# A change to a kernel

A Trainium2 kernel in raw Bass. Each change is traced through the code before it is run; then its result is given, and at the end why.

## The inputs

From the reference program:

~~~python
D_MODEL = 1024
BATCH = 1
SEQ = 128
DEPTH = 2
DEC_BATCH = 1
DEC_SEQ = 512
PAST_LEN = 128
GRID_W = 64
HEAD_DIM = 64
N_GROUPS = 4
GROUP_WIDTH = D_MODEL // N_GROUPS
N_HEADS = GROUP_WIDTH // HEAD_DIM
D_FF = ((8 * D_MODEL // 3 + 255) // 256) * 256
N_MOD = 9
GLA_RANK = 16
GLA_TAU = 16.0
CHUNK = 64
Q_BLOCK = 128
NA_KH = 8
NA_KW = 16
NA_QC = 16
NA_KCB = NA_QC + NA_KW
ROPE_BASE = 10000.0
EPS = 1e-6
SPLIT_SIZES = (GROUP_WIDTH,) * 4 + (2 * GLA_RANK,) + (GROUP_WIDTH,) * 3 + (GROUP_WIDTH,) * 4 + (2 * N_HEADS, 2 * N_HEADS) + (GROUP_WIDTH,) * 4
N_IN = sum(SPLIT_SIZES)
SPLIT_POINTS = tuple(int(s) for s in np.cumsum(SPLIT_SIZES)[:-1])
kernel_name = 'hybrid_diffusion_step'
~~~

The reference program's inputs, by name, type and shape:

~~~text
x_prompt: float32 [1, 128, 1024]
x_sample: float32 [1, 512, 1024]
cache_na_k: float32 [1, 2, 4, 128, 64]
cache_na_v: float32 [1, 2, 4, 128, 64]
state_gla: float32 [1, 2, 2, 4, 64, 64]
state_mlstm_C: float32 [1, 2, 2, 4, 64, 64]
state_mlstm_n: float32 [1, 2, 2, 4, 64]
state_mlstm_m: float32 [1, 2, 2, 4]
state_ret: float32 [1, 2, 2, 4, 64, 64]
c: float32 [1, 1024]
c_ctx: float32 [1024]
w_mod: float32 [2, 1024, 9216]
b_mod: float32 [2, 9216]
norm_w: float32 [2, 6, 1024]
ffn_w1: float32 [2, 2, 1024, 2816]
ffn_w3: float32 [2, 2, 1024, 2816]
ffn_w2: float32 [2, 2, 2816, 1024]
w_in: float32 [2, 1024, 3888]
w_out: float32 [2, 1024, 1024]
gla_w_a2: float32 [2, 2, 16, 256]
gla_b_a: float32 [2, 2, 256]
gla_norm_w: float32 [2, 64]
na_rpb: float32 [2, 4, 15, 31]
mlstm_b_i: float32 [2, 2, 4]
mlstm_b_f: float32 [2, 2, 4]
ret_decay: float32 [2, 2, 4]
ret_norm_w: float32 [2, 64]
~~~

## The kernel

This version passes the check below. Parts that the changes do not touch are left out, as marked.

~~~python
import concourse.bass as bass
from concourse import mybir
from contextlib import ExitStack
FP = mybir.dt.float32
FR = mybir.dt.float32r
ALU = mybir.AluOpType
ACT = mybir.ActivationFunctionType
AXX = mybir.AxisListType.X
P = 128
DM = 1024
KT = DM // P
SEQ, DEC = 128, 512
NTOK = SEQ + DEC
NT = NTOK // P
HALF = NTOK // 2
DEPTH = 2
FF = 2816
FT = FF // P
HD = 64
NH = 4
GW = NH * HD
EPS = 1e-6
BANK = 512
# ... lines 24 to 31 left out
ROWS, GRID_W, WIN = DEC // 64, 64, 16
# ... lines 33 to 63 left out
AFTER = {p[0]: i + 1 for i, p in enumerate(PIECES) if p[0] is not None}
# ... lines 65 to 70 left out
for _name, _w in (("ident", P), ("ones", P), ("rope", NT * 2 * HD), ("namask", HD), ("causal", 2 * P),
                  ("anti", 2 * P), ("block", P), ("blockn", SW), ("diff", 2 * P), ("posrow", 2 * P),
                  ("poscol", 2), ("carry", NTOK), ("pick", 2)):
# ... lines 74 to 78 left out
for _name, _w in (("bmod", 9 * KT), ("normw", 6 * KT), ("ba", 4), ("gb", 1), ("m0", 1), ("rd", 12),
                  ("gnw", HD), ("rnw", HD), ("kc", 2 * P), ("vc", GW)):
# ... lines 81 to 83 left out
def build(nc, I, O):
    ctx = ExitStack()
    with ctx:
# ... lines 87 to 93 left out
        x_flat = sb("xT", KT * NTOK)[:, :]
        xT = x_flat.rearrange("p (k n) -> p k n", k=KT)
        spill = nc.dram_tensor("spill", (P, KT, NTOK), FP, kind="Internal").ap()
# ... lines 97 to 103 left out
        rstd = sb("rstd", NTOK)
# ... lines 105 to 107 left out
        h2 = split_sb("h2", KT * NTOK)[:, :, :].rearrange("p s (k n) -> p s k n", k=KT)
# ... lines 109 to 114 left out
        a2 = nc.alloc_sbuf_tensor_at("hidden", [P, 2, GF_T * NTOK], FR, offset=arena_at)[:, :, :]\
            .rearrange("p s (k n) -> p s k n", k=GF_T)
        ps = ctx.enter_context(nc.psum_tensor("ps", [P, 8 * BANK], FP))
# ... lines 118 to 123 left out
        def area(a, w):
            return arena[:, a:a + w]
        def tiles(ap, n):
            return ap.rearrange("p (t n) -> p t n", t=n)
        sqb = area(2 * GF_T * NTOK, NTOK)
        mrow = area(2 * GF_T * NTOK + NTOK, 256)
        yT = tiles(area(ARENA_W - KT * NTOK, KT * NTOK), KT)
        FM = tiles(area(0, 2560), 4)
        Vc = area(2560, 1300).rearrange("p (t h w) -> p t h w", t=NT, h=NH)
        ktC = [area(3864 + 1280 * z, 1280) for z in range(2)]
        Oc = area(6424, 1280)
        CT = area(7704, 1300).rearrange("p (t h w) -> p t h w", t=NT, h=NH)
        WL = [area(9004 + 512 * i, 512).rearrange("p (a f i) -> p a f i", a=2, f=2) for i in (0, 1)]
        GY = area(10028, NTOK)
        GT = area(10668, 160).rearrange("p (t a r) -> p t a r", t=NT, a=4)
        Asb = [area(10832 + 512 * i, 512).rearrange("p (a f i) -> p a f i", a=2, f=2) for i in (0, 1)]
        Tst = area(11856, 1300).rearrange("p (t f w) -> p t f w", t=NT, f=2)
        Sin = area(13156, 1300).rearrange("p (t f w) -> p t f w", t=NT, f=2)
        wa2 = area(14456, 4 * P)
        cat = [tiles(area(15616 + 1280 * i, 1280), 2) for i in range(3)]
        OT = tiles(area(19456, 1280), NT)
        OTh = area(19456, 1280).rearrange("p (a e) -> p a e", e=HD)
        GX = rstd[:, :]
        GM, GF, GK = area(7704, NTOK), area(8344, NTOK), area(9004, NTOK)
        FMa = tiles(x_flat[:, 0:2560], 4)
        Va, Ga = x_flat[:, 2560:3840], x_flat[:, 3840:5120]
        QA = [area(16896, 1280), area(6424, 1280)]
        KA = [area(18176, 1280), area(7704, 1280)]
        ktA = area(5144, 1280)
        RQK = tiles(area(0, 2560), NT)
        Vd, Gd = area(2560, 1280), area(3864, 1280)
        rot = [area(9004 + 512 * i, 512) for i in (0, 1)]
        Dm = area(18176, 1024).rearrange("p (z a f i) -> p z a f i", z=2, a=2, f=2)
        qdec = area(10288, 512).rearrange("p (z f i) -> p z f i", z=2, f=2)
        FMd = tiles(x_flat[:, 0:2560], 4)
        ktD = x_flat[:, 2560:3840]
        QD = tiles(x_flat[:, 3840:5120], 2)
        qk2 = nc.alloc_sbuf_tensor_at("na_qk", [P, 2, 4 * NTOK], FR, offset=arena_at + 4 * 5144)[:, :, :]\
            .rearrange("p s (f n) -> p s f n", f=4)
        kc2 = nc.alloc_sbuf_tensor_at("na_kc", [P, 2, 2 * P], FR, offset=arena_at + 4 * 14456)[:, :, :]\
            .rearrange("p s (f n) -> p s f n", f=2)
        knew = tiles(area(10288, 2 * P), 2)
# ... lines 166 to 172 stand in the diff
        anti = C("anti").rearrange("p (z i) -> p z i", z=2)
        once = lambda name: ctx.enter_context(nc.semaphore(name))
        cond_loaded, const_loaded, x_loaded = once("cond_loaded"), once("const_loaded"), once("x_loaded")
        rpb_loaded = sem("rpb_loaded")
        wa2_loaded = sem("wa2_loaded")
        first_loaded = [sem(f"first{i}_loaded") for i in range(SLOTS)]
        loaded = [sem(f"slot{i}_loaded") for i in range(SLOTS)]
        pool_hi = sem("pool_hi")
        split_done = sem("split_done")
        mrow_ready = sem("mrow_ready")
        mtr_done = sem("mtr_done")
        turn_begun = sem("turn_begun")
        split_begun = sem("split_begun")
        a_hi = sem("a_hi")
        a_lo = sem("a_lo")
        acc_add = sem("acc_add")
        y_scaled = sem("y_scaled")
        y_norm = sem("y_norm")
# ... lines 191 to 253 left out
        na_s = sem("na_s")
        na_read = sem("na_read")
# ... lines 256 to 259 left out
        na_ptc = sem("na_ptc")
        na_o = sem("na_o")
        na_oc = sem("na_oc")
# ... lines 263 to 271 left out
        use = lambda n: 16 * ((n if n < MOD_U else n - MOD_U) // SLOTS + 1)
# ... lines 273 to 277 left out
        HEADS = [(h // 2, h % 2) for h in range(NH)]
# ... lines 279 to 304 left out
        with nc.Fori(0, DEPTH) as l:
            with nc.Block() as block:
# ... lines 307 to 358 left out
                def _(pool):
                    def split(n, words, i=0, du=2):
# ... lines 361 to 371 left out
                        for q in range(PARTS):
                            at = slice(q * step, (q + 1) * step)
                            nc.gpsimd.tensor_scalar(w[:, 0, at], src[:, at], 1.0, 1.0, ALU.mult, ALU.mult)\
                                .then_inc(pool_hi, 1)
                        for q in range(PARTS):
                            at = slice(q * step, (q + 1) * step)
# ... lines 378 to 404 left out
                def _(pe):
                    mm = pe.matmul
# ... lines 407 to 411 left out
                    def three_pass(out, w, x, first, last):
                        mm(out, w[0], x[0], start=first, stop=False)
                        mm(out, w[0], x[1], start=False, stop=False)
                        return mm(out, w[1], x[0], start=False, stop=last)
                    def mod(n, i=0, du=2):
                        pe.wait_ge(arrival(n), i * (8 * du) + use(n))
                        pe.wait_ge(unit_evac, i * du + (whole(n) + 1))
                        w = tiles(slot_ap(n, SLOT_W), KT)
                        for k in range(KT):
                            strip = slice(k % 4 * 32, k % 4 * 32 + 2)
                            last = mm(ps[strip, half(n):half(n) + 256], cond[:, k, :], w[:, k, :],
                                      start=k < 4, stop=k >= 4)
                        last.then_inc(unit_done, 1)
                    def mod_turn(n, q, i=0):
                        pe.wait_ge(mrow_ready, i + (q + 1))
                        pe.sem_inc(turn_begun, 1)
                        for m in range(2):
                            c = half(n) + BANK + 2 * m
                            last = mm(ps[:, c:c + 2], mrow[:, m * P:(m + 1) * P], C("pick"), start=True, stop=True)
                        last.then_inc(mtr_done, 1)
                    def sums(v, n=None):
                        if n:
                            pe.wait_ge(unit_evac, EV(n - 1))
                        if v and v % 2 == 0:
                            for k in range(KT):
                                pe.wait_ge(sq_ready, KT * v + k + 1)
                                for a in range(2):
                                    last = mm(ps[:, (2 + a) * BANK:(2 + a) * BANK + HALF], ones, yT[:, k, a * HALF:(a + 1) * HALF],
                                              start=k == 0, stop=k == KT - 1)
                        else:
                            pe.wait_ge(acc_add, KT * ((v + 1) // 2 + 1))
                            for a in range(2):
                                last = mm(ps[:, (2 + a) * BANK:(2 + a) * BANK + HALF], ones, rstd[:, a * HALF:(a + 1) * HALF],
# ... lines 445 to 448 left out
                    def feature_major(base, w, x, cols=P, between=None, need=None):
                        nk = w.shape[2]
                        for a in range(2):
                            for k in range(nk):
                                if need and a == 0:
                                    need(k)
                                last = three_pass(ps[0:cols, base + a * BANK:base + a * BANK + HALF],
# ... lines 456 to 461 left out
                    def first_products(s, base, blocks):
                        for k in range(KT):
                            pe.wait_ge(h_ready, KT * s + k + 1)
                            for b, w in enumerate(blocks):
                                for a in range(2):
                                    c = base + (2 * b + a) * BANK
                                    last = three_pass(ps[0:w.shape[3], c:c + HALF], (w[:, 0, k, :], w[:, 1, k, :]),
# ... lines 469 to 527 left out
                    def dense(count):
                        for _ in range(count):
                            p = next(line)
                            n, kind, i, j = PIECES[p]
                            if p >= 2 and BY_DVE[p - 2]:
                                pe.wait_ge(dense_dve, N_DVE[p - 2])
                            elif p >= 2:
                                pe.wait_ge(dense_act, N_ACT[p - 2])
                            if kind == "pre":
                                last = mm(ps[:, BANK_OF(p):BANK_OF(p) + HALF], wa2[64:96, i * P:(i + 1) * P],
                                          GX[64:96, j * HALF:(j + 1) * HALF], start=True, stop=True)
                                last.then_inc(dense_done, 1)
                                continue
                            pe.wait_ge(split_done, SD(n))
                            nk = 6 if n >= U_O1 else KT
                            w = split_ap(n, nk * 256).rearrange("p s (k c) -> p s k c", k=nk)
                            if kind == "feat":
                                for k in range(nk):
                                    last = three_pass(ps[:, BANK_OF(p):BANK_OF(p) + HALF],
                                                      [w[:, v, k, i * P:(i + 1) * P] for v in range(2)],
                                                      [h2[:, v, k, j * HALF:(j + 1) * HALF] for v in range(2)],
                                                      k == 0, k == nk - 1)
                            else:
                                for t in range(i, i + j):
                                    c = BANK_OF(p) + (t - i) * GW
                                    for k in range(KT):
                                        last = three_pass(ps[:, c:c + GW],
                                                          [h2[:, v, k, t * P:(t + 1) * P] for v in range(2)],
                                                          [w[:, v, k, :] for v in range(2)], k == 0, k == KT - 1)
                            last.then_inc(dense_done, 1)
                    def tr(col, src, rows=P):
                        return pe.transpose(ps[:, col:col + rows], src, ident[0:rows, 0:rows])
# ... lines 560 to 566 left out
                    def scan_group(g, z, k2, q2, qi, kt, v, vw):
                        fill = FILL[g, z]
                        for t in range(NT):
                            if t >= 2:
                                pe.wait_ge(t_done, R(g, z, t - 2))
                            for f in range(2):
                                c = (4 + t % 2) * BANK + f * 2 * vw
                                last = mm(ps[:, c:c + 2 * vw], kt[:, t, f * P:(f + 1) * P],
                                          v[:, t, 2 * f * vw:2 * (f + 1) * vw], start=True, stop=True)
                            last.then_inc(u_done, 1)
                        dense(fill[1])
                        def scores(t):
# ... lines 579 to 583 left out
                            if g == G_C:
                                for f, a in HEADS:
                                    row = z * NH + 2 * f + a
                                    c = b + a * BANK + GW + f * P
                                    mm(ps[:, c:c + P], ident[:, row:row + 1].to_broadcast([P, P]),
                                       GY[:, t * P:(t + 1) * P], start=True, stop=True)
                            for f, a in HEADS:
                                rows = slice(a * HD, (a + 1) * HD)
                                c = b + a * BANK + f * P
                                last = mm(ps[:, c:c + P], k2[rows, f, t * P:(t + 1) * P],
                                          q2[rows, f, t * P:(t + 1) * P], start=True, stop=True)
                            last.then_inc(p_done, 1)
                        def output(t):
# ... lines 597 to 607 left out
                            for h, (f, a) in enumerate(HEADS):
                                last = mm(ps[:, o + h * vw:o + (h + 1) * vw], Asb[t % 2][:, a, f, :],
                                          v[:, t, h * vw:(h + 1) * vw], start=h == 0, stop=own,
                                          skip_group_check=True)
                            if t:
                                for f in range(2):
                                    c = o + f * P if g != G_C else (2 * (t % 2) + f) * BANK + GW
                                    s = (Tst if g == G_A else Sin)[:, t, f, 0:2 * vw]
                                    last = mm(ps[:, c:c + 2 * vw], qi[:, f, t * P:(t + 1) * P], s,
# ... lines 617 to 619 left out
                        for t in range(NT):
                            if t + 1 < NT:
                                scores(t + 1)
                            dense(fill[2 + t])
# ... lines 624 to 644 left out
                    dense(11)
# ... lines 646 to 649 left out
                    dense(3)
                    pe.wait_ge(gate_exp, 1)
                    for t in range(NT):
                        for a, rows in enumerate((GX, GF, GM, GK)):
                            tr((t * 4 + a) * 8, rows[0:8, t * P:(t + 1) * P], 8)
                    for z in range(2):
                        for f in range(2):
                            c = BANK + (z * 2 + f) * NT
                            for a in range(2):
                                row = z * NH + 2 * f + a
                                last = mm(ps[a * HD:(a + 1) * HD, c:c + NT],
# ... lines 661 to 663 left out
                    for z in range(2):
                        if z == 0:
                            dense(FILL[G_C, z][0])
                            pe.wait_ge(kt_ready, 2)
                        else:
                            pe.wait_ge(wa2_loaded, 16)
                            dense(FILL[G_C, z][0])
                            pe.wait_ge(ot_done, R(G_C, 0, NT - 1))
                        scan_group(G_C, z, FM[:, 2:4, :], FM[:, 0:2, :], FM[:, 0:2, :], tiles(ktC[z], NT),
                                   Vc.rearrange("p t h w -> p t (h w)"), HD + 1)
                    dense(1)
                    pe.wait_ge(ot_done, R(G_C, 1, NT - 1))
                    concat(1)
                    dense(1)
                    for z in range(2):
                        if z:
                            dense(1)
# ... lines 681 to 684 left out
                        ten_turns(lambda i: tiles(KA[z], 2)[:, i % 2, i // 2 * P:(i // 2 + 1) * P],
                                  akt_done, akt_ready, 3 * z)
                        dense(FILL[G_A, z][0])
                        pe.wait_ge(akt_ready, 3 * z + 3)
                        scan_group(G_A, z, tiles(KA[z], 2), tiles(QA[z], 2), tiles(QA[z], 2),
                                   tiles(ktA, NT), tiles(Va, NT), HD)
                    dense(2)
                    pe.wait_ge(ot_done, R(G_A, 1, NT - 1))
                    concat(2)
                    pe.wait_ge(rot_ready, 1)
                    pe.wait_ge(cat_done, 6)
                    for t in range(NT):
                        if t >= 2:
                            pe.wait_ge(rt_evac, t - 1)
                        for f in range(4):
                            last = tr((2 + t % 2) * BANK + f * P, RQK[:, t, f * P:(f + 1) * P])
                        last.then_inc(rt_done, 1)
                    pe.wait_ge(rt_evac, NT)
                    for z in range(2):
                        if z:
                            pe.wait_ge(ot_done, R(G_D, 0, NT - 1))
                        dense(FILL[G_D, z][0])
                        pe.wait_ge(kt_ready, 2 + z + 1)
                        scan_group(G_D, z, FMd[:, 2:4, :], FMd[:, 0:2, :], QD, tiles(ktD, NT), tiles(Vd, NT), HD)
                    dense(3)
                    pe.wait_ge(ot_done, R(G_D, 1, NT - 1))
# ... lines 711 to 734 stand in the diff
                            pe.wait_ge(na_ptc, b)
# ... lines 736 to 770 stand in the diff
                    w = split_ap(U_O2, SLOT_W).rearrange("p s (k c) -> p s k c", k=2)
                    for m in range(KT):
                        if m >= 4:
                            pe.wait_ge(y_sum, m - 3)
                        for a in range(2):
                            c = (2 * (m % 4) + a) * BANK
                            for k in range(2):
                                last = three_pass(ps[:, c:c + HALF],
                                                  [w[:, v, k, m * P:(m + 1) * P] for v in range(2)],
                                                  [h2[:, v, 6 + k, a * HALF:(a + 1) * HALF] for v in range(2)],
                                                  k == 0, k == 1)
                        last.then_inc(dense_done, 1)
                    pe.wait_ge(y_sum, KT)
                    sums(3, U_FFN[2])
                    sums(4, U_FFN[2])
                    ffn(2, 1)
                    sums(5, U_ALL)
                @block.scalar
                def _(act):
                    def fn(out, in_, f, **kw):
                        return act.activation(out, in_, f, **kw)
                    def ln_exp():
                        act.preload_act_table_set("natural_log_exp_and_others")
                    def norm(v, n0):
                        for k in range(KT):
# ... lines 796 to 808 left out
                            if v % 2:
# ... lines 810 to 812 left out
                                for c, cols in enumerate((slice(0, SEQ), slice(SEQ, NTOK))):
                                    last = fn(yT[:, k, cols], yT[:, k, cols], ACT.Copy,
# ... lines 815 to 821 left out
                    def modulate(s):
                        for k in range(KT):
                            act.wait_ge(hmul_ready, KT * s + k + 1)
                            for c, cols in enumerate((slice(0, SEQ), slice(SEQ, NTOK))):
# ... lines 826 to 828 left out
                    def ffn(s, j):
                        def one(n, i2, f, count, per):
# ... lines 831 to 834 left out
                            fn(f, rstd[:, :], ACT.Copy).then_inc(a_hi, 1)
# ... lines 836 to 839 left out
                        for grp in range(2):
# ... lines 841 to 843 left out
                            if s == 0:
                                with act.Fori(0, GF_T) as i:
                                    one(n + 1, i, hi[:, bass.ds(i * NTOK, NTOK)], c, 1)
                            else:
                                with act.Fori(0, GF_T // 2) as i:
                                    for u in range(2):
                                        one(n + u, i, hi[:, bass.ds(i * (2 * NTOK) + u * NTOK, NTOK)], c + u, 2)
                                one(n + GF_T - 1, 0, a2[:, 0, GF_T - 1, :], c + GF_T - 1, 0)
                    tail = iter(range(len(PIECES)))
                    def drain(count):
                        for _ in range(count):
# ... lines 855 to 857 left out
                            cols = slice(j * HALF, (j + 1) * HALF)
                            src = ps[:, BANK_OF(p):BANK_OF(p) + (HALF if kind != "tok" else j * GW)]
                            if kind == "pre":
                                z, f = i // 2, i % 2
                                b = W("ba")[:, i:i + 1]
                                fn(tiles(KA[z], 2)[:, f, cols], src, ACT.Abs, bias=b)
                                last = fn(tiles(QA[z], 2)[:, f, cols], src, ACT.Identity, bias=b)
                            elif kind == "tok":
                                dst = {U_C + 2: None, U_C + 3: Oc, U_A: Va, U_A + 3: Ga, U_D: RQK[:, :, 0:GW],
                                       U_D + 1: RQK[:, :, GW:2 * GW], U_D + 2: Vd, U_D + 3: Gd, U_B + 2: Vn}[n]
                                if n == U_C + 2:
                                    last = fn(Vc[:, i:i + j, :, 0:HD],
                                              src.rearrange("p (t h e) -> p t h e", t=j, h=NH), ACT.Copy)
                                else:
                                    if len(dst.shape) == 2:
                                        dst = tiles(dst, NT)
                                    last = fn(dst[:, i:i + j, :], tiles(src, j), ACT.Copy,
                                              scale=QSCALE if n == U_D else 1.0)
                            elif n in (U_B, U_B + 1):
                                f = 2 * (n - U_B) + i
                                if n == U_B + 1 and j == 0:
                                    act.wait_ge(qd_ready, 2)
                                    fn(knew[:, i, :], src[:, 0:P], ACT.Copy)
                                fn(qk2[:, 0, f, cols], src, ACT.Copy, scale=QSCALE if n == U_B else 1.0)\
                                    .then_inc(dense_hi, 1)
                                continue
                            else:
# ... lines 885 to 888 left out
                                last = fn(dst, src, ACT.Copy, scale=QSCALE if n in (U_C, U_A + 1) else 1.0)
                            last.then_inc(dense_act, 1)
                    def ten_copies(dst, turned, copied, n):
                        for g, (a, w) in enumerate(((0, 512), (512, 512), (1024, 256))):
                            act.wait_ge(turned, n + g + 1)
                            b = (2 + g % 2) * BANK
                            fn(dst[:, a:a + w], ps[:, b:b + w], ACT.Copy).then_inc(copied, 1)
                    def softplus(buf, n):
                        act.drain()
                        fn(buf, buf, ACT.Exp, scale=-1.0)
                        act.drain()
                        return fn(buf, buf, ACT.Ln, bias=1.0)
                    def head_rstd(c):
                        ln_exp()
                        act.wait_ge(nrm_in, c)
                        fn(small[:, 64:84], small[:, 64:84], ACT.Ln, scale=1.0 / HD, bias=eps)
                        act.drain()
                        fn(small[:, 64:84], small[:, 64:84], ACT.Exp, scale=-0.5).then_inc(nrm_out, 1)
                    def concat(c):
                        ten_copies(cat[c - 1].rearrange("p k n -> p (k n)"), cat_t, cat_done, 3 * (c - 1))
                    def cat_upper(k):
# ... lines 910 to 916 stand in the diff
                        if Z(g, z) > 1:
                            act.wait_ge(o_done, R(g, z, -1))
                        src = I["st_c"][l, z] if g == G_C else I["st_ad"][l, 0 if g == G_A else 1, z]
                        act.dma_start(Sin[:, order(z)[0], :, 0:w], src).then_inc(init_loaded, 16)
                    def state_out(g, z):
                        w = SW if g == G_C else P
                        act.wait_ge(t_done, R(g, z, 0))
                        act.dma_start((O["mc"], O["gla"], O["ret"])[g][l, z], Tst[:, 0, :, 0:w]).then_inc(st_out, 16)
                    def decays(z):
                        act.wait_ge(ad_ready, z + 1)
                        d = small[:, DEC_AT[z]:DEC_AT[z] + 30]
                        fn(QA[z], KA[z], ACT.Exp, scale=1.0 / TAU)
                        fn(KA[z], KA[z], ACT.Exp, scale=-1.0 / TAU)
                        fn(d, d, ACT.Exp, scale=1.0 / TAU).then_inc(ae_ready, 1)
                    eps = small[:, 255:256]
                    act.wait_ge(x_loaded, 16)
                    act.wait_ge(const_loaded, 16)
# ... lines 934 to 948 left out
                    act.dma_start(O["mm"][l], small[0:8, 0:1]).then_inc(m_out, 16)
# ... lines 950 to 955 left out
                    fn(GT.rearrange("p t a r -> p (t a r)"), ps[:, 0:160], ACT.Copy)
                    fn(small[:, 24:44], ps[:, BANK:BANK + 20], ACT.Copy).then_inc(gate_cols, 1)
# ... lines 958 to 985 left out
                    for z in range(2):
# ... lines 987 to 998 left out
                        else:
                            act.wait_ge(lg_ready, 2)
                            for zz in range(2):
                                for h, (f, a) in enumerate(HEADS):
# ... lines 1003 to 1019 left out
                    for t in range(NT):
                        act.wait_ge(rt_done, t + 1)
                        b = (2 + t % 2) * BANK
                        fn(FMd[:, :, t * P:(t + 1) * P], tiles(ps[:, b:b + BANK], 4), ACT.Copy).then_inc(rt_evac, 1)
# ... lines 1024 to 1031 left out
                    fn(Gd, Gd, ACT.Silu).then_inc(act_gate, 1)
                    drain(1)
                    head_rstd(2)
                    drain(2)
                    act.dma_start(rpb, I["rpb"][l]).then_inc(rpb_loaded, 16)
                    act.wait_ge(spilled, 16)
                    act.dma_start(xT, spill).then_inc(reloaded, 16)
                    act.dma_start(O["nak"][l], knew).then_inc(na_out, 16)
                    act.dma_start(O["nav"][l], Vn[:, 0, :]).then_inc(na_out, 16)
                    for k in range(4):
                        cat_upper(k)
                    concat(3)
                    for k in (4, 5):
                        cat_upper(k)
                    ln_exp()
                    def probs(b):
                        n = P if b < NH else NTOK
                        act.wait_ge(na_max, b + 1)
# ... lines 1050 to 1063 stand in the diff
                        turned(b)
                        if b + 2 < NT * NH:
                            probs(b + 2)
                        if b >= NH:
                            drain(1)
                    cat_upper(6)
                    cat_upper(7)
                    act.wait_ge(na_out, 32)
                    norm(3, 0)
                    norm(4, 0)
                    modulate(2)
                    ffn(2, 1)
                    norm(5, U_ALL - KT)
                @block.vector
                def _(dve):
                    V = nc.vector
                    dve.sem_inc(unit_evac, 2)
                    dve.sem_inc(a_lo, 1)
# ... lines 1082 to 1086 left out
                    normw = tiles(W("normw"), 6)
# ... lines 1088 to 1090 left out
                    def mod_cols(n, q, i1=0):
                        dve.wait_ge(mtr_done, i1 + (q + 1))
                        m = i1 * 2 + 2 * q
                        V.tensor_tensor(modS[:, bass.ds(m, 2), :], tiles(ps[:, half(n) + BANK:half(n) + BANK + 4], 2),
# ... lines 1095 to 1115 left out
                    def norm_step(s, k):
                        parts = tuple(enumerate((slice(0, SEQ), slice(SEQ, NTOK))))
# ... lines 1118 to 1145 left out
                    def ffn(s, j):
# ... lines 1147 to 1162 left out
                        y0 = ARENA_W - KT * NTOK
                        for grp in range(2):
# ... lines 1165 to 1167 left out
                            if s == 0:
                                mod_rows(n, 0)
                                with dve.Fori(0, GF_T) as i:
                                    mod_cols(n, q, i)
                                    one(n + 1, i, bass.ds(i * NTOK, NTOK), c, 1)
# ... lines 1173 to 1175 left out
                            else:
                                with dve.Fori(0, GF_T // 2) as i:
                                    for u in range(2):
                                        one(n + u, i, bass.ds(i * (2 * NTOK) + u * NTOK, NTOK), c + u, 2)
                                one(n + GF_T - 1, 0, slice((GF_T - 1) * NTOK, GF_T * NTOK), c + GF_T - 1, 0)
# ... lines 1181 to 1185 left out
                            with dve.Fori(0, KT // 2 - 1) as i:
                                for u in range(2):
                                    down(n + 2 + u, i, arena[:, bass.ds(i * (2 * NTOK) + (y0 + (2 + u) * NTOK), NTOK)],
# ... lines 1189 to 1193 left out
                    def lows(count):
                        for _ in range(count):
# ... lines 1196 to 1198 left out
                            cols = slice(j * HALF, (j + 1) * HALF)
                            dve.wait_ge(dense_hi, N_DVE[p])
                            V.scalar_tensor_tensor(qk2[:, 1, f, cols], ps[:, BANK_OF(p):BANK_OF(p) + HALF],
                                                   QSCALE if n == U_B else 1.0, qk2[:, 0, f, cols].bitcast(FP),
                                                   ALU.mult, ALU.subtract).then_inc(dense_dve, 1)
                    def scan_group(g, z, bmask, decay, between=None):
                        def attention(t):
# ... lines 1206 to 1213 left out
                            if g == G_C:
                                for f, a in HEADS:
# ... lines 1216 to 1229 left out
                        def output(t):
                            dve.wait_ge(o_done, R(g, z, t))
                            o = (4 + t % 2) * BANK
                            if g == G_C:
                                out = tiles(ps[:, o:o + 2 * SW], NH)
                                if t == 0:
                                    V.tensor_copy(CT[:, t], out).then_inc(ot_done, 1)
                                else:
                                    b = 2 * (t % 2) * BANK
                                    inter = tiles(ps[:, b:b + 2 * BANK], 2)[:, :, GW:GW + SW]
# ... lines 1240 to 1246 left out
                            elif z == 0:
                                V.tensor_copy(OT[:, t, :], ps[:, o:o + GW]).then_inc(ot_done, 1)
                            else:
                                V.tensor_tensor(OT[:, t, :], OT[:, t, :], ps[:, o:o + GW], ALU.add)\
# ... lines 1251 to 1254 left out
                        for t in range(NT):
                            dve.wait_ge(u_done, R(g, z, t))
                            c = (4 + t % 2) * BANK
                            u = tiles(ps[:, c:c + 2 * w], 2)
# ... lines 1259 to 1293 left out
                    def cat_lower(k):
                        dve.wait_ge(cat_hi, k + 1)
                        V.tensor_tensor(h2[:, 1, k, :], cat[k // 2][:, k % 2, :], h2[:, 0, k, :].bitcast(FP),
# ... lines 1297 to 1320 left out
                    Tq = area(11856, 1280).rearrange("p (a e) -> p a e", e=HD)
# ... lines 1322 to 1357 left out
                    V.memset(area(2560, 1300), 1.0)
# ... lines 1359 to 1369 left out
                    for z, rows in ((1, slice(0, 8)), (0, slice(0, 4))):
                        for cols, init in (((0, SEQ), 0.0), ((SEQ, NTOK), m0[rows, :])):
                            s = slice(*cols) if z == 0 else slice(cols[1] - 1, cols[0] - 1 if cols[0] else None, -1)
                            V.tensor_tensor_scan(out=GM[rows, s], data0=GY[rows, s], data1=GX[rows, s], initial=init,
                                                 op0=ALU.add, op1=ALU.max)
                        s = slice(None) if z == 0 else slice(None, None, -1)
                        V.tensor_tensor_scan(out=GF[rows, s], data0=carry[rows, :], data1=GY[rows, s], initial=0.0,
# ... lines 1377 to 1392 left out
                    V.tensor_tensor(tiles(GF[0:8, :], NT), tiles(GY[0:8, :], NT),
                                    mprev.unsqueeze(2).to_broadcast([8, NT, P]), ALU.add)
                    V.tensor_tensor(tiles(GK[0:8, :], NT), tiles(GX[0:8, :], NT),
# ... lines 1396 to 1398 left out
                    keys = ps[:, 2 * BANK:2 * BANK + 1280].rearrange("p (t h e) -> p t h e", t=NT, h=NH)
                    for z in range(2):
                        V.tensor_tensor(ktC[z].rearrange("p (t h e) -> p t h e", t=NT, h=NH), keys,
                                        GT[:, :, 3, z * NH:(z + 1) * NH].unsqueeze(3).to_broadcast([P, NT, NH, HD]),
                                        ALU.mult).then_inc(kt_ready, 1)
                    def log_decay(z, part):
                        s = slice(None) if z == 0 else slice(None, None, -1)
# ... lines 1406 to 1408 left out
                        elif part in (1, 2):
                            dve.drain()
                            V.tensor_tensor_scan(out=tiles(QA[z], 2)[:, part - 1, s], data0=carry,
                                                 data1=tiles(KA[z], 2)[:, part - 1, s], initial=0.0,
                                                 op0=ALU.mult, op1=ALU.add)
                        else:
                            dve.drain()
                            b3 = tiles(QA[z], 2 * NT)
                            mid, end = (b3[:, :, 63], b3[:, :, P - 1]) if z == 0 else (b3[:, :, 64], b3[:, :, 0])
                            V.tensor_tensor(tiles(KA[z], 2 * NT), b3, mid.unsqueeze(2).to_broadcast([P, 2 * NT, P]),
# ... lines 1419 to 1423 left out
                    for z in range(2):
# ... lines 1425 to 1430 left out
                        dt = tiles(d, NT)
# ... lines 1432 to 1447 left out
                    V.tensor_tensor(OT, OT, tiles(Oc, NT), ALU.mult).then_inc(fin_ready, 1)
# ... lines 1449 to 1451 left out
                    def rotate(t):
                        if t == 0:
                            dve.wait_ge(dense_act, N_ACT[AFTER[U_D + 1] - 1])
                        x8 = tiles(RQK[:, t, :], 2 * NH)
                        x5 = RQK[:, t, :].rearrange("p (h a b e) -> p h a b e", h=2 * NH, a=2, b=2)
# ... lines 1457 to 1464 left out
                        last = V.tensor_tensor(RQK[:, t, :], RQK[:, t, :], rot[t % 2], ALU.add)
# ... lines 1466 to 1489 left out
                    kc = tiles(W("kc"), 2)
                    dve.wait_ge(dec_ready, 1)
                    for z in range(2):
                        if z:
                            dve.wait_ge(o_done, R(G_D, 0, NT - 1))
                        V.tensor_tensor(ktD.rearrange("p (t h e) -> p t h e", t=NT, h=NH),
                                        RQK[:, :, GW:2 * GW].rearrange("p t (h e) -> p t h e", h=NH),
# ... lines 1497 to 1502 left out
                        V.tensor_tensor(QD.rearrange("p f (t i) -> p f t i", t=NT),
                                        FMd[:, 0:2, :].rearrange("p f (t i) -> p f t i", t=NT),
                                        qdec[:, z].unsqueeze(2).to_broadcast([P, 2, NT, P]), ALU.mult)\
                            .then_inc(qd_ready, 1)
                        scan_group(G_D, z, C("block"), lambda f, t: small[:, 168 + 2 * z + f:169 + 2 * z + f],
                                   lambda t: lows(1) if t else None)
                    V.tensor_copy(kc2[:, 0], kc)
                    dve.drain()
                    V.tensor_tensor(kc2[:, 1], kc, kc2[:, 0].bitcast(FP), ALU.subtract)
                    head_norm(2, W("rnw"), Gd, True)
                    for k in range(4):
                        cat_lower(k)
                    dve.drain()
                    def na_in(b):
                        t, h = b // NH, b % NH
                        c = (h % 2) * BANK
                        s = SB[b % 2]
# ... lines 1520 to 1532 stand in the diff
                                        negate=True).then_inc(na_max, 1)
                    def na_norm(b):
                        sb, n = SB[b % 2], P if b < NH else NTOK
                        dve.wait_ge(na_e, b + 1)
                        V.reciprocal(small[:, 220 + b:221 + b], small[:, 200 + b:201 + b])
# ... lines 1538 to 1559 stand in the diff
                            r3 = rpb.rearrange("p (m c) -> p m c", c=HD)
                            V.tensor_tensor(r3, r3, C("namask").unsqueeze(1).to_broadcast([P, 14 * NH, HD]), ALU.add)
                            dve.drain()
                    cat_lower(6)
                    cat_lower(7)
                    for m in range(KT):
                        dve.wait_ge(dense_done, len(PIECES) + m + 1)
                        V.tensor_tensor(halves(yT[:, m, :]), halves(yT[:, m, :]), acc(2 * (m % 4) * BANK), ALU.add)\
                            .then_inc(y_sum, 1)
                        if m >= 2:
                            add_square(3, m - 2)
                    for k in (KT - 2, KT - 1):
                        add_square(3, k)
                    dve.wait_ge(reloaded, 16)
                    norm_out(1)
                    norm_in(2)
                    ffn(2, 1)
                    norm_out(2)
# ... lines 1578 to 1586 left out
def constants():
# ... lines 1588 to 1590 left out
        at, w = CONSTS[name]
# ... lines 1592 to 1595 left out
    tok = np.arange(DEC)
# ... lines 1597 to 1615 left out
    put("carry", np.broadcast_to(np.arange(NTOK) % P != 0, (P, NTOK)))
    return c
def lay_out(v):
    import numpy as np
    f = np.float32
    def blocks(w, cols):
        n = w.shape[-1] // cols
# ... lines 1623 to 1626 left out
    d["x"] = np.ascontiguousarray(x.T.reshape(KT, P, NTOK).transpose(1, 0, 2))
# ... lines 1628 to 1634 left out
    sizes = [GW] * 4 + [32] + [GW] * 7 + [8, 8] + [GW] * 4
    at = np.concatenate([[0], np.cumsum(sizes)])
# ... lines 1637 to 1644 left out
    wo = v["w_out"].reshape(DEPTH, 4, GW, DM)[:, [2, 0, 3, 1]].reshape(DEPTH, KT, P, DM)
# ... lines 1646 to 1666 left out
    part("vc")[:] = v["cache_na_v"][0].transpose(0, 2, 1, 3).reshape(DEPTH, P, GW)
# ... lines 1668 to 1670 left out
    for h in range(NH):
        fa, a = h // 2, h % 2
        rows, cols = slice(a * HD, (a + 1) * HD), slice(a * HD, (a + 1) * HD)
        st[:, 0, :, rows, fa, cols] = v["state_gla"][0, :, :, h]
        st[:, 1, :, rows, fa, cols] = v["state_ret"][0, :, :, h]
        sc[:, :, rows, fa, a * (HD + 1):a * (HD + 1) + HD] = v["state_mlstm_C"][0, :, :, h]
        sc[:, :, rows, fa, a * (HD + 1) + HD] = v["state_mlstm_n"][0, :, :, h]
# ... lines 1678 to 1683 left out
OUTS = {"y": (P, KT, NTOK), "nak": (DEPTH, P, 2, P), "nav": (DEPTH, P, GW), "gla": (DEPTH, 2, P, 2, P),
        "ret": (DEPTH, 2, P, 2, P), "mc": (DEPTH, 2, P, 2, SW), "mm": (DEPTH, 8, 1)}
def kernel(**inputs):
# ... lines 1687 to 1691 left out
    I = {k: nc.dram_tensor("in_" + k, a.shape, FP, kind="ExternalInput").ap() for k, a in arrays.items()}
# ... lines 1693 to 1696 left out
    y = o["y"].transpose(2, 1, 0).reshape(NTOK, DM)
# ... lines 1698 to 1702 left out
    mm = o["mm"][:, :, 0].reshape(1, DEPTH, 2, NH)
    return (np.ascontiguousarray(y[:SEQ])[None], np.ascontiguousarray(y[SEQ:])[None],
            np.ascontiguousarray(nak), np.ascontiguousarray(nav),
            heads(o["gla"], HD, 0, HD), heads(o["mc"], HD + 1, 0, HD), heads(o["mc"], HD + 1, HD, HD + 1)[..., 0],
            np.ascontiguousarray(mm), heads(o["ret"], HD, 0, HD))
~~~

## The check

Each version is built for the chip and then run in the instruction-level simulator with its race detector on. The run must end, and the outputs must be finite and agree with the reference within bounds. A version can fail by a data race, a semaphore race, a deadlock, NaN or inf, wrong values, a read of memory that it has not written, or a refusal by the build. The simulator fills memory that was never written with NaN and refuses most reads of bytes that still belong to an earlier tile.

## Change 1, to the kernel above

~~~diff
--- before.py
+++ after.py
@@ -166,7 +166,7 @@
         Vn = RQK[:, :, 0:GW]
         SB = [area(2560 + NTOK * i, NTOK) for i in (0, 1)]
         cat.append(tiles(area(3864, 1280), 2))
-        PT = area(14968, NTOK)
+        PT = [tiles(area(14968, NTOK), NT), RQK[:, :, GW:GW + P]]
         rpb = area(10832, NH * 14 * HD)
         ident, ones = C("ident"), C("ones")
         causal = C("causal").rearrange("p (z i) -> p z i", z=2)
@@ -711,24 +711,25 @@
                     concat(3)
                     vc = W("vc")
                     vb = Vn
-                    def na_scores(b):
-                        t, h = b // NH, b % NH
-                        f, a = HEADS[h]
-                        if b >= 2:
-                            pe.wait_ge(na_read, b - 1)
-                        if b >= 3:
-                            pe.wait_ge(na_oc, b - 2)
-                        rows = slice(a * HD, (a + 1) * HD)
-                        c = a * BANK
-                        q = [qk2[rows, p, f, t * P:(t + 1) * P] for p in range(2)]
-                        def keys(c, k):
-                            return three_pass(ps[:, c:c + k[0].shape[-1]], q, k, True, True)
+                    def na_scores(pair):
+                        t, f = pair // 2, pair % 2
+                        if pair:
+                            pe.wait_ge(na_read, 2 * pair)
+                        def keys(columns, source, k):
+                            for i, j in ((0, 0), (0, 1), (1, 0)):
+                                for a in range(2):
+                                    rows = slice(a * HD, (a + 1) * HD)
+                                    c = columns[a]
+                                    last = mm(ps[:, c:c + k.stop - k.start], qk2[rows, i, f, t * P:(t + 1) * P],
+                                              source[rows, j, k], start=(i, j) == (0, 0), stop=i == 1)
+                                    if (i == 1) and (t == 0 or source is not key):
+                                        last.then_inc(na_s, 1)
+                        key = qk2[:, :, 2 + f, :]
                         if t == 0:
-                            last = keys(c, [qk2[rows, p, 2 + f, 0:P] for p in range(2)])
+                            keys((0, BANK), key, slice(0, P))
                         else:
-                            keys(c, [qk2[rows, p, 2 + f, P:NTOK] for p in range(2)])
-                            last = keys((4 + a) * BANK, [kc2[rows, p, f, :] for p in range(2)])
-                        last.then_inc(na_s, 1)
+                            keys((0, BANK), key, slice(P, NTOK))
+                            keys((4 * BANK, 4 * BANK + P), kc2[:, :, f, :], slice(0, P))
                     def na_turn(b):
                         pe.wait_ge(na_n, b + 1)
                         if b:
@@ -736,35 +737,36 @@
                         for j in range(1 if b < NH else NT):
                             last = tr(2 * BANK + j * P, SB[b % 2][:, j * P:(j + 1) * P])
                         last.then_inc(na_pt, 1)
-                    def na_values(b):
-                        t, h = b // NH, b % NH
+                    def na_values(pair):
+                        t, f = pair // 2, pair % 2
                         n = 1 if t == 0 else NT
-                        pe.wait_ge(na_ptc, b + 1)
-                        if b >= 2:
-                            pe.wait_ge(na_oc, b - 1)
-                        if b + 1 < NT * NH:
-                            pe.wait_ge(na_read, b + 2)
-                        o = (5 - b % 2) * BANK + GW
-                        rows = slice(h % 2 * HD, (h % 2 + 1) * HD)
+                        pe.wait_ge(na_ptc, 2 * pair + 2)
+                        if pair:
+                            pe.wait_ge(na_oc, pair)
                         for j in range(n):
                             v = vb[:, 0, :] if t == 0 else vb[:, 1 + j, :] if j < NT - 1 else vc
-                            last = mm(ps[rows, o:o + P], v[:, h * HD:(h + 1) * HD], PT[:, j * P:(j + 1) * P],
-                                      start=j == 0, stop=j == n - 1)
-                        last.then_inc(na_o, 1)
+                            for a in range(2):
+                                h = 2 * f + a
+                                last = mm(ps[a * HD:(a + 1) * HD, 5 * BANK:5 * BANK + P], v[:, h * HD:(h + 1) * HD],
+                                          PT[a][:, j, :], start=j == 0, stop=j == n - 1)
+                                if j == n - 1:
+                                    last.then_inc(na_o, 1)
                     pe.wait_ge(dense_dve, N_DVE[-1])
                     na_scores(0)
-                    na_scores(1)
                     pe.wait_ge(dense_act, N_ACT[AFTER[U_B + 2] - 1])
                     pe.wait_ge(cat_done, 9)
-                    for b in range(NT * NH):
-                        na_turn(b)
-                        if b + 2 < NT * NH:
-                            na_scores(b + 2)
-                        if b == NH:
+                    for pair in range(NT * 2):
+                        na_turn(2 * pair)
+                        if pair + 1 < NT * 2:
+                            na_scores(pair + 1)
+                        if pair == 2:
                             pe.wait_ge(cat_split, 6)
-                        if b >= NH:
+                        if pair >= 2:
                             dense(1)
-                        na_values(b)
+                        na_turn(2 * pair + 1)
+                        if pair >= 2:
+                            dense(1)
+                        na_values(pair)
                     pe.wait_ge(split_done, SD(U_O2))
                     pe.wait_ge(cat_split, KT)
                     pe.wait_ge(dense_act, N_ACT[-1])
@@ -910,7 +912,7 @@
                         if k < 6:
                             act.wait_ge(cat_done, 3 * (k // 2 + 1))
                         else:
-                            act.wait_ge(na_oc, NT * NH)
+                            act.wait_ge(na_oc, NT * 2)
                         fn(h2[:, 0, k, :], cat[k // 2][:, k % 2, :], ACT.Copy).then_inc(cat_hi, 1)
                     def state_in(g, z):
                         w = SW if g == G_C else P
@@ -1050,14 +1052,11 @@
                         fn(SB[b % 2][:, 0:n], SB[b % 2][:, 0:n], ACT.Exp, bias=small[:, 176 + b:177 + b],
                            accum_out=small[:, 200 + b:201 + b]).then_inc(na_e, 1)
                     def turned(b):
-                        n = P if b < NH else NTOK
+                        n = 1 if b < NH else NT
                         act.wait_ge(na_pt, b + 1)
-                        if b:
-                            act.wait_ge(na_o, b)
-                        for a in range(0, n, BANK):
-                            w = min(BANK, n - a)
-                            last = fn(PT[:, a:a + w], ps[:, 2 * BANK + a:2 * BANK + a + w], ACT.Copy)
-                        last.then_inc(na_ptc, 1)
+                        if b >= 2:
+                            act.wait_ge(na_o, 2 * (b // 2))
+                        fn(PT[b % 2][:, 0:n, :], tiles(ps[:, 2 * BANK:2 * BANK + n * P], n), ACT.Copy).then_inc(na_ptc, 1)
                     probs(0)
                     probs(1)
                     for b in range(NT * NH):
@@ -1520,13 +1519,14 @@
                         dve.wait_ge(na_s, b + 1)
                         if b >= 2:
                             dve.wait_ge(na_pt, b - 1)
+                        d = 4 * BANK + h % 2 * P
                         if t == 0:
                             V.tensor_copy(s[:, 0:P], ps[:, c:c + P]).then_inc(na_read, 1)
                             n = P
                         else:
                             m = (h * 14 + 6 - 2 * (t - 1)) * HD
                             V.tensor_tensor(s[:, 0:DEC], ps[:, c:c + DEC], rpb[:, m:m + DEC], ALU.add)
-                            V.tensor_copy(s[:, DEC:NTOK], ps[:, c + 4 * BANK:c + 4 * BANK + P]).then_inc(na_read, 1)
+                            V.tensor_copy(s[:, DEC:NTOK], ps[:, d:d + P]).then_inc(na_read, 1)
                             n = NTOK
                         dve.drain()
                         V.tensor_reduce(out=small[:, 176 + b:177 + b], in_=s[:, 0:n], op=ALU.max, axis=AXX,
@@ -1538,22 +1538,21 @@
                         dve.drain()
                         V.tensor_scalar(sb[:, 0:n], sb[:, 0:n], small[:, 220 + b:221 + b], None, ALU.mult)\
                             .then_inc(na_n, 1)
-                    def na_outp(b):
-                        t, h = b // NH, b % NH
-                        rows = slice(h % 2 * HD, (h % 2 + 1) * HD)
-                        dve.wait_ge(na_o, b + 1)
-                        o = (5 - b % 2) * BANK + GW
-                        V.tensor_copy(cat[3][rows, h // 2, t * P:(t + 1) * P], ps[rows, o:o + P]).then_inc(na_oc, 1)
+                    def na_outp(pair):
+                        t, f = pair // 2, pair % 2
+                        dve.wait_ge(na_o, 2 * pair + 2)
+                        V.tensor_copy(cat[3][:, f, t * P:(t + 1) * P], ps[:, 5 * BANK:5 * BANK + P]).then_inc(na_oc, 1)
                     na_in(0)
                     na_in(1)
                     na_norm(0)
-                    for b in range(NT * NH):
-                        if b + 1 < NT * NH:
-                            na_norm(b + 1)
-                        if b + 2 < NT * NH:
-                            na_in(b + 2)
-                        na_outp(b)
-                        if b == 1:
+                    for pair in range(NT * 2):
+                        na_norm(2 * pair + 1)
+                        if pair + 1 < NT * 2:
+                            na_in(2 * pair + 2)
+                            na_in(2 * pair + 3)
+                            na_norm(2 * pair + 2)
+                        na_outp(pair)
+                        if pair == 0:
                             cat_lower(4)
                             cat_lower(5)
                             dve.wait_ge(rpb_loaded, 16)
~~~

### Trace

1. The hunks in order.
- `PT` becomes two tiles: the old 640 columns at 14968, and `RQK[:, :, GW:GW + P]`.
- `na_scores` goes from one head to a pair. It touches banks 0, 1 and 4 (formerly 4 and 5), `na_s`, and waits on `na_read`. The `na_oc` wait goes.
- `na_values` goes from a head to a pair: bank 5 columns 0..127, `na_o` twice, waits on `na_ptc` and `na_oc`.
- The PE main loop runs 10 pairs, with two turns and up to two `dense(1)` each.
- `cat_upper` waits for `na_oc` 10 instead of 20.
- `turned` writes `PT[b % 2]` in one ScalarE copy and waits on `na_o` from b = 2.
- `na_in` reads the cached scores at `4 * BANK + h % 2 * P`.
- `na_outp` copies 128 partitions per pair, and the VectorE loop is regrouped by pairs.

2. New tile space. `PT[0]` covers 14968..15608; `kc2` ends at 14456 + 512 = 14968 and `cat[0]` starts at 15616, so it is clear. `RQK` has 512 columns per token tile: `Vn` takes 0..255, `PT[1]` takes 256..383. Does an old use of 256..511 remain live? Its last printed reader is the `ktD` multiply in the VectorE z loop, done before the `kc2` copies and `na_in(0)`. `turned(1)` follows `na_pt` 2, which follows `na_n` from VectorE after `na_in`. That chain orders it. The first read of `PT[1]` comes after `na_ptc` 2, and only the j < n blocks are read that were written.

3. The one-instruction ScalarE copy. For t ≥ 1 it reads 640 fp32 columns from 2*BANK, crossing from bank 2 into bank 3. The Trainium skill (Advanced Engine Details and Errata) says one instruction may read several PSUM banks on trn2. The shapes are [P, 5, P] on both sides. The operand is legal.

4. Counts of `na_s`. For t = 0 the increment falls on (1,0), once for each a: two per pair. For t ≥ 1 the `key` call is excluded by `source is not key` and the `kc2` call gives two. Pairs 0 to 9 give 20 in all, and `na_in(19)` waits for 20. The totals agree.

5. Could the regrouping deadlock? Take pair 2. PE `na_turn(4)` needs `na_n` 5, given by `na_norm(4)` at the end of VectorE's pair 1. `na_scores(3)` needs `na_read` 6, given by `na_in(5)`, also in pair 1. VectorE then does `na_norm(5)`, `na_in(6)` (`na_s` 7, `na_pt` 5), and `na_in(7)`, which needs `na_pt` 6 from `na_turn(5)`; that needs `na_n` 6, already given by `na_norm(5)`. ScalarE `turned(4)` needs `na_o` 4 from pair 1's values; `turned(5)` also needs only 4. `na_values(2)` needs `na_ptc` 6 and `na_oc` 2. No cycle appears in the printed waits. The omitted parts of `drain` limit this to what is printed. The last pair skips the extra `na_in` calls, and `na_oc` ends at 10, matching `cat_upper`.

6. Reuse of score banks. `na_scores(pair)` waits for `na_read` 2*pair, so both heads of the previous pair have been read out of banks 0, 1 and 4. The removed `na_oc` wait protected the sharing of banks 4 and 5 between scores and values; values now sit in bank 5 alone. That closes.

7. Values in bank 5. For t ≥ 1 the matmuls alternate a = 0 (partitions 0..63) and a = 1 (64..127), each starting at j = 0. Does the second start clear the first's bits? The Trainium skill's PSUM page makes the zero region the bank times the quadrants written: quadrants 0-1 against 2-3. The two groups are separate. VectorE waits for both increments, `2 * pair + 2`, before reading. This place is sound.

8. Scores in banks 0 and 1. `keys((0, BANK), key, ...)` alternates a, but each head has its own bank. Bank 0 receives (0,0) with start, then (0,1) and (1,0) accumulating; bank 1 likewise. Sound.

9. Cached-key scores, first at pair 2 (t = 1, f = 0): `keys((4 * BANK, 4 * BANK + P), kc2[:, :, f, :], slice(0, P))`. Both heads go to bank 4, columns 0..127 and 128..255, all 128 output partitions each. By hand:
- i,j = 0,0, a = 0: start True, hi·hi written to 0..127, bits set.
- i,j = 0,0, a = 1: start True. Does this touch head 0? The zero region is the whole 2 KiB bank over all four quadrants, so the bits of columns 0..127 are cleared while the data stay. Columns 128..255 are written.
- i,j = 0,1, a = 0: start False, bits clear, so hi·lo **overwrites** hi·hi.
- i,j = 0,1, a = 1: bits set, adds.
- i,j = 1,0: both add.
Head a = 1 gets the full sum. Head a = 0 keeps only the two small correction products; its leading product is lost. The old code ran three passes to completion in `(4 + a) * BANK`, so the case did not arise.

10. Does the loss reach an output? `V.tensor_copy(s[:, DEC:NTOK], ps[:, d:d + P])` puts those scores directly into the softmax for the even heads h = 0 and 2, for t = 1..4 at both layers. Scores against 128 cached keys collapse to nearly zero, so probabilities over 640 columns change, then `cat[3]`, the output product and `y`. The result is finite, with errors of the order of the attention itself.

11. Other hazards in bank 4. `last.then_inc(na_s, 1)` for a = 0 comes before the a = 1 matmul into the same bank. `na_in(4)` waits for `na_s` 5, not 6, then reads bank 0 and afterwards bank 4 columns 0..127, while the last matmul into columns 128..255 has no wait against it. On hardware that is a possible bank conflict; the bytes are disjoint, and the 512-column read of bank 0 comes first, so overlap in time is unlikely. Also, a = 0 and a = 1 use rows 0..63 and 64..127, two row tiles writing one bank; the PSUM page warns that this can collide too. Both are possible rather than certain at the check.

12. Weighing. The cleared written-bits in bank 4 give a wrong sum on every schedule, since PE writes land in issue order, and the PSUM page says that the chip raises no error for it. The unordered bank sharing of step 11 is the second candidate, should the detector judge by bank. A check on overlapping accumulation groups is a third; its behaviour does not show in the printed lines. The forecast is finite, wrong attention outputs.

Verdict before the run: it gives wrong values (chance of passing: 4 in 100).

### Result

The version failed with a data race.

~~~text
PsumBankConflict: PSUM bank conflict (core 0): PE WRITE(ps) and the earlier PE WRITE(ps) both use PSUM bank 4, partitions 0-31, and nothing orders them: the earlier instruction is PE instruction #5780 and engine PE is only synchronized with PE instructions through #5770. PSUM collision: two Tensor Engine matmuls from different row tiles (stationary operands at SBUF partitions 0 and 64, tiling mode 64x128) write the same PSUM bank quadrant (partitions 0-127 and 0-127) without ordering. The PE array runs different row tiles of one tiling mode concurrently; on trn2 this is NRT error 1004 (PSUM_COLLISION) at 4 or more fp32 columns per matmul and silently wrong sums at 1-2 columns.
Prior Instruction I-5808 :  PE Matmult out=[dt.float32@ps_set+2048:[[4096, 128], [1, 128]]] in=[dt.float32r@na_kc_52_set:[[512, 64], [1, 128]], dt.float32r@na_qk_51_set+128:[[5120, 64], [1, 128]]] start_tensor_calc=True stop_tensor_calc=False tile_size=(64, 128) tile_position=(0, 0) 
Current Instruction I-5809 :  PE Matmult out=[dt.float32@ps_set+2176:[[4096, 128], [1, 128]]] in=[dt.float32r@na_kc_52_set+32768:[[512, 64], [1, 128]], dt.float32r@na_qk_51_set+327808:[[5120, 64], [1, 128]]] start_tensor_calc=True stop_tensor_calc=False tile_size=(64, 128) tile_position=(64, 0) 
~~~

## Trying a fix

Step 11 names this fault: I-5808 and I-5809 are the cached-key matmuls, row tiles 0 and 64, at `ps_set+2048` and `+2176`, both bank 4. Separate banks 4 and 5 cure it, and step 9's lost sum; bank 5 then needs `na_oc` and `na_read` waits against values.

~~~diff
--- before.py
+++ after.py
@@ -730,5 +730,6 @@
                         else:
                             keys((0, BANK), key, slice(P, NTOK))
-                            keys((4 * BANK, 4 * BANK + P), kc2[:, :, f, :], slice(0, P))
+                            pe.wait_ge(na_oc, pair - 1)
+                            keys((4 * BANK, 5 * BANK), kc2[:, :, f, :], slice(0, P))
                     def na_turn(b):
                         pe.wait_ge(na_n, b + 1)
@@ -744,4 +745,6 @@
                         if pair:
                             pe.wait_ge(na_oc, pair)
+                        if pair + 1 < NT * 2:
+                            pe.wait_ge(na_read, 2 * pair + 4)
                         for j in range(n):
                             v = vb[:, 0, :] if t == 0 else vb[:, 1 + j, :] if j < NT - 1 else vc
@@ -1520,5 +1523,5 @@
                         if b >= 2:
                             dve.wait_ge(na_pt, b - 1)
-                        d = 4 * BANK + h % 2 * P
+                        d = c + 4 * BANK
                         if t == 0:
                             V.tensor_copy(s[:, 0:P], ps[:, c:c + P]).then_inc(na_read, 1)
~~~

Each row tile now has its own banks, 0 and 4 or 1 and 5. Scores enter bank 5 after the last values are copied; values enter it after both next scores are read. `na_in(2 * pair + 3)` precedes `na_outp(pair)` and needs only `na_turn(2 * pair + 1)`, already issued, so the waits form no cycle in the printed lines. The interleaved column-tile value groups at t of 1 and above remain unproved by the first run; they use different quadrants. Chance of passing: 87 in 100.

The patched version passed the check.

The run confirms the bank split and its waits together; no hunk was run alone, and the patched version was not run on a chip. The patch cures the fault. At pair 0 the `na_read` wait protects nothing in bank 5, because the scores of pair 1 do not use that bank. The forecast's "needs only `na_turn(2 * pair + 1)`" is false: `na_in` also waits for `na_s`, given by `na_scores(pair + 1)`.

## Why change 1 failed

The deciding rule is on the Trainium skill's PSUM page: different row tiles may not write one bank and quadrant together, and software must order them. Disjoint columns do not help. Before the change, `(4 + a) * BANK` gave each row tile its own bank.

A chip would fail as well: the page measured error 1004 for such writes at 4 or more fp32 columns, and these have 128.

The trace in hindsight. Step 11 reached the cause, "two row tiles writing one bank", but called it "possible rather than certain at the check", and step 12 ranked it second behind the cleared bits. The assumption left unchecked was that the detector needs an actual overlap in time. The check names a race detector, and the printed lines already gave two adjacent matmuls with no wait, the same bank, all 128 output partitions and operands at partitions 0 and 64. That alone meets the rule, at the first pair of cached-key matmuls.

Step 12 used "PE writes land in issue order" to make the wrong sum certain; the row-tile warning is the exception to leaning on that here. The arithmetic of step 9 agrees with the zero-region rule, but its wrong values were not run: the conflict stopped the check at the second cached-key matmul, before the first overwriting one. The patched version has neither fault, because the heads have separate banks.

To carry over. When matmuls from different row tiles of one tiling mode, such as those here whose operands start at SBUF partitions 0 and 64, have no wait between them, check that they do not write the same PSUM bank and quadrant. Give each row tile its own bank, or make the later matmul wait for the earlier one's completion. Neither disjoint columns nor queue order on TensorE makes two row tiles of one tiling mode safe in one bank and quadrant.
